# A change to a kernel

A Trainium2 kernel in raw Bass. Each change is traced through the code before it is run; then its result is given, and at the end why.

## The inputs

From the reference program:

~~~python
D_MODEL = 1024
BATCH = 1
SEQ = 512
DEPTH = 2
DEC_BATCH = 8
DEC_SEQ = 8
PAST_LEN = 4096
PAGE_SIZE = 128
CONV_WIDTH = 512
CONV_K = 3
RET_HEADS = 4
RET_DK = 128
RET_DV = 256
RET_QK_WIDTH = RET_HEADS * RET_DK
RET_V_WIDTH = RET_HEADS * RET_DV
RET_CHUNK = 128
MEM_LEN = 256
MEM_HEADS = 4
MEM_HEAD_DIM = 128
MEM_WIDTH = MEM_HEADS * MEM_HEAD_DIM
N_BRANCH = 3
D_FF = 4 * D_MODEL
ROPE_BASE = 10000.0
LN_EPS = 1e-5
GN_EPS = 1e-6
DEEPNORM_ALPHA = (2 * DEPTH) ** 0.25
DEEPNORM_BETA = (8 * DEPTH) ** -0.25
SPLITS = (CONV_WIDTH, CONV_WIDTH, CONV_WIDTH, RET_QK_WIDTH, RET_QK_WIDTH,
          RET_V_WIDTH, RET_V_WIDTH, MEM_WIDTH, N_BRANCH * D_MODEL)
IN_WIDTH = sum(SPLITS)
kernel_name = "hybrid_conv_retention_memory_deepnorm_step"
_drawn_inputs = setup_inputs
def setup_inputs(seed: int = 0) -> dict:
    key = jax.random.key(seed)
    ks = jax.random.split(key, 24)
    f32 = jnp.float32
    nrm = lambda k, shape, scale: jax.random.normal(k, shape, f32) * scale
    return {
        "x_prompt": nrm(ks[0], (BATCH, SEQ, D_MODEL), 1.0),
        "x_sample": nrm(ks[1], (DEC_BATCH, DEC_SEQ, D_MODEL), 1.0),
        "cache_mem_k": nrm(ks[2], (DEPTH, DEC_BATCH, MEM_LEN, MEM_HEADS, MEM_HEAD_DIM), 1.0),
        "cache_mem_v": nrm(ks[3], (DEPTH, DEC_BATCH, MEM_LEN, MEM_HEADS, MEM_HEAD_DIM), 1.0),
        "state_conv": nrm(ks[4], (DEPTH, DEC_BATCH, CONV_K - 1, CONV_WIDTH), 1.0),
        "state_ret": nrm(ks[5], (DEPTH, DEC_BATCH, RET_HEADS, RET_DK, RET_DV), RET_DK ** -0.5),
        "mem_prompt": nrm(ks[6], (BATCH, MEM_LEN, D_MODEL), 1.0),
        "w_in": nrm(ks[7], (DEPTH, D_MODEL, IN_WIDTH), D_MODEL ** -0.5),
        "b_gate": nrm(ks[8], (DEPTH, N_BRANCH * D_MODEL), 0.02),
        "conv_w": nrm(ks[9], (DEPTH, CONV_K, CONV_WIDTH), CONV_K ** -0.5),
        "ret_gn_g": 1.0 + nrm(ks[10], (DEPTH, RET_V_WIDTH), 0.02),
        "w_conv_out": nrm(ks[11], (DEPTH, CONV_WIDTH, D_MODEL), CONV_WIDTH ** -0.5),
        "w_ret_out": nrm(ks[12], (DEPTH, RET_V_WIDTH, D_MODEL), RET_V_WIDTH ** -0.5),
        "w_mem_out": nrm(ks[13], (DEPTH, MEM_WIDTH, D_MODEL), MEM_WIDTH ** -0.5),
        "w_out": nrm(ks[14], (DEPTH, D_MODEL, D_MODEL), DEEPNORM_BETA * D_MODEL ** -0.5),
        "w_mem_kv": nrm(ks[15], (DEPTH, D_MODEL, 2 * MEM_WIDTH), D_MODEL ** -0.5),
        "ln1_g": 1.0 + nrm(ks[16], (DEPTH, D_MODEL), 0.02),
        "ln1_b": nrm(ks[17], (DEPTH, D_MODEL), 0.02),
        "w_up": nrm(ks[18], (DEPTH, D_MODEL, D_FF), D_MODEL ** -0.5),
        "w_down": nrm(ks[19], (DEPTH, D_FF, D_MODEL), DEEPNORM_BETA * D_FF ** -0.5),
        "ln2_g": 1.0 + nrm(ks[20], (DEPTH, D_MODEL), 0.02),
        "ln2_b": nrm(ks[21], (DEPTH, D_MODEL), 0.02),
    }
def setup_inputs(seed=0):
    import zlib
    import numpy as np
    out = dict(_drawn_inputs(seed))
    spreads = {}
    factors = {'b_gate': 8.0, 'ret_gn_g': 8.0}
    for name, (base, spread) in spreads.items():
        noise = np.random.default_rng([zlib.crc32(name.encode()), seed]).standard_normal(out[name].shape)
        drawn = base * np.exp(spread * noise) if base else spread * noise
        out[name] = __import__('jax').numpy.asarray(drawn.astype(out[name].dtype))
    for name, factor in factors.items():
        out[name] = (out[name] * factor).astype(out[name].dtype)
    return out
~~~

## The kernel

This version passes the check below. Parts that the changes do not touch are left out, as marked.

~~~python
import numpy as np
import concourse.bass as bass
from concourse import mybir
F32 = mybir.dt.float32
F32R = mybir.dt.float32r
ALU = mybir.AluOpType
ACT = mybir.ActivationFunctionType
AX = mybir.AxisListType
DEPTH = 2
D = 1024
SEQ, NB, TS = 512, 8, 8
NS = NB * TS
N = NS + SEQ
HALF = N // 2
P = 128
KT = D // P
CW, H, DK, DV, ML = 512, 4, 128, 256, 256
CHUNK = 128
NCH = SEQ // CHUNK
ALPHA = (2 * DEPTH) ** 0.25
LN_EPS, GN_EPS = 1e-5, 1e-6
ATT_SCALE = P ** -0.5
RET_SCALE = DK ** -0.5
LOG_G = [float(np.log1p(-np.exp2(-5.0 - h))) for h in range(H)]
G_CHUNK = [float(np.exp(CHUNK * g)) for g in LOG_G]
G_TS = [float(np.exp(TS * g)) for g in LOG_G]
PAD = NB * (TS + 2) + SEQ + 2
C_CB, C_CC, C_CH, C_RQ, C_MQ, C_GATE = 0, 512, 1024, 1536, 4608, 5120
T_RQK, T_RV, T_RG, T_RO, T_KV, T_MQ, T_CC, T_CH, T_CB = 0, 8, 16, 24, 40, 48, 52, 56, 60
T_AM, T_WO, T_FF, TILES = 64, 96, 104, 168
STATE_RING = 6
GRP = NB // 2
GT = GRP * TS
KV_RING = 5
SHIFT_TILES = 2
LAST_BY_POOL = 3
RING = 4
PIECE = KT * P
K_COS = 0
K_SIN = K_COS + N
K_DMP = K_SIN + N
K_DMS = K_DMP + H * P
K_QDP = K_DMS + H * NS
K_QDS = K_QDP + H * P
K_KDP = K_QDS + H * NS
K_KDS = K_KDP + H
K_ID = K_KDS + H * GRP
K_MEAN = K_ID + P
K_ALL = K_MEAN + P
V_BG, V_GN, V_CONV, V_LG1, V_LB1, V_LG2, V_LB2 = 0, 24, 32, 44, 52, 60, 68
V_ALL = 76
SIDE = [[], [], [], []]
# ... lines 53 to 71 left out
def use(l, bank, tag):
    return l * len(SIDE[bank]) + SIDE[bank].index(tag) + 1
def layers(nc, xT, memT, kT_cache, v_cache, conv_state, ret_state, w_in, w_conv_out, w_ret_out,
# ... lines 75 to 77 left out
    def place(name, shape, dt, offset=None):
        size = 4 * int(np.prod(shape[1:]))
        if offset is None:
            offset, at[0] = at[0], at[0] + (size + 31) // 32 * 32
        return nc.alloc_sbuf_tensor_at(name, shape, dt, offset=offset)
    def here():
        return at[0]
    stage = place("stage", [P, 2, KT, 2 * P], F32)
    w_hi = place("w_hi", [P, RING, PIECE], F32R)
    w_lo = place("w_lo", [P, RING, PIECE], F32R)
    x_hi = place("x_hi", [P, KT, N], F32R)
    x_lo = place("x_lo", [P, KT, N], F32R)
    a_bhi = here()
    b_hi = place("b_hi", [P, KT, N], F32R)
    a_blo = here()
    b_lo = place("b_lo", [P, KT, N], F32R)
# ... lines 94 to 104 left out
    S = place("S", [P, H, DV], F32, a_r + 8192)
    on = place("on", [P, H, DV], F32, a_r + 12288)
    prod = place("prod", [P, 512], F32, a_r + 16384)
    a_g = here()
# ... lines 109 to 114 left out
    def c_at(name, shape, dt, first):
        return place(name, shape, dt, a_c + 4 * first)
# ... lines 117 to 142 left out
    relu = c_at("relu", [P, 2, N], F32, 0)
    relu4 = c_at("relu4", [P, 4, HALF], F32, 0)
    y = c_at("y", [P, KT, N], F32, 2 * N)
    shift = c_at("shift", [P, N], F32, 9728)
    racc, dacc, sqacc, var = (place(n, [P, N], F32, a_g + 4 * N * i)
                              for i, n in enumerate(("racc", "dacc", "sqacc", "var")))
    sq = place("sq", [P, 2, N], F32, a_g + 20 * N)
# ... lines 150 to 167 left out
    per_d = table_sb[:, K_MEAN:K_MEAN + P]
    def const3(first, a, b, p=P):
        return table_sb[0:p, first:first + a * b].rearrange("p (a b) -> p a b", a=a)
    def vcol(i):
        return vec[:, i:i + 1]
# ... lines 173 to 179 left out
    gp = nc.alloc_psum_tensor("gp", [P, 4, 512], F32)
    qb = nc.alloc_psum_tensor("qb", [P, 4, 512], F32)
    def pair(par):
        return gp[:, 2 * par:2 * par + 2, 0:HALF]
    COLS = (slice(0, HALF), slice(HALF, N))
    def halves(ap):
        return ap.rearrange("p (a b) -> p a b", a=2)
    sem = nc.alloc_semaphore
    split_done = sem("split_done")
    tile_done = sem("tile_done")
    pair_free = [sem(f"pair_free{i}") for i in range(2)]
    stage_full = [sem(f"stage_full{i}") for i in range(2)]
    hi_done = sem("hi_done")
# ... lines 193 to 195 left out
    dve_step = sem("dve_step")
# ... lines 197 to 211 left out
    relu_a, hidden_a = sem("relu_a"), sem("hidden_a")
# ... lines 213 to 241 left out
    r_ready, lb1_in = sem("r_ready"), sem("lb1_in")
    y_ready = [sem(f"y_ready{h}") for h in range(2)]
    relu_in = sem("relu_in")
    hid_ready = sem("hid_ready")
    km_out, st_out, tail_out, y_out = sem("km_out"), sem("st_out"), sem("tail_out"), sem("y_out")
    def filled(eng, l, bank, tag):
        eng.wait_ge(side_full[bank], use(l, bank, tag))
    def drained(eng, l, bank, tag):
        eng.wait_ge(side_free[bank], use(l, bank, tag) + 1)
    def tile_is_done(eng, l, t):
        eng.wait_ge(tile_done, l * TILES + t + 1 + RING)
    block_cm = nc.Block()
    block = block_cm.__enter__()
    @block.sync
    def _(sp):
        def load(l, t, half, src):
            sp.wait_ge(split_done, l * TILES + t + 2)
            rows = src.shape[0] * src.shape[1] // P
            sp.dma_start(stage[:, half, 0:rows, :], src.rearrange("l (k p) c -> p (l k) c", p=P)).then_inc(stage_full[half], 16)
        def four(l, t, w, col, rows=slice(0, D)):
            for i in range(2):
                load(l, t + 2 * i, i, w[bass.ds(l, 1), rows, bass.ds(col + i * 2 * P, 2 * P)])
        def x_pair(h, p):
            rows = slice(2 * p * P, (2 * p + 2) * P)
            return dict(out=r[:, 2 * p:2 * p + 2, COLS[h]], in_=xT[rows, COLS[h]].rearrange("(k p) c -> p k c", p=P))
        for q in range(KT):
            rows = slice(q % 4 * 2 * P, (q % 4 + 1) * 2 * P)
            src = w_in[0:1, rows, C_RQ + q // 4 * 2 * P:C_RQ + (q // 4 + 1) * 2 * P]
            sp.dma_start(stage[:, q // 4, q % 4 * 2:q % 4 * 2 + 2, :],
                         src.rearrange("l (k p) c -> p (l k) c", p=P)).then_inc(first_in[q], 16)
        for p in range(KT // 2):
            sp.dma_start(**x_pair(1, p)).then_inc(x_in[1][p], 16)
        sp.dma_start(table_sb[:, 0:K_DMP], table[:, 0:K_DMP]).then_inc(rope_in, 16)
        four(0, 4 + T_RQK, w_in, 512 + C_RQ)
        sp.dma_start(table_sb[:, K_DMP:K_ALL], table[:, K_DMP:K_ALL]).then_inc(table_in, 16)
        for l in range(DEPTH):
            for j in range(2 if l == 0 else 0, 6):
                four(l, j * 4 + T_RQK, w_in, j * 512 + C_RQ)
            for j in range(2):
                four(l, j * 8 + T_RO, w_in, j * 512 + C_GATE + D)
                four(l, j * 8 + T_RO + 4, w_ret_out, j * 512)
            for j in range(2):
                four(l, j * 4 + T_KV, w_mem_kv, j * 512)
            four(l, T_MQ, w_in, C_MQ)
            four(l, T_CC, w_in, C_CC)
            for j in range(2):
                four(l, j * 4 + T_CH, w_in, j * (C_CB - C_CH) + C_CH)
            for br, w in ((0, w_conv_out), (1, w_mem_out)):
                for j in range(4):
                    load(l, j * 4 + T_AM + 16 * br, 0,
                         w_in[bass.ds(l, 1), :, bass.ds(j * 2 * P + C_GATE + 2 * D * br, 2 * P)])
                    load(l, j * 4 + T_AM + 16 * br + 2, 1, w[bass.ds(l, 1), :, bass.ds(j * 2 * P, 2 * P)])
            for j in range(2):
                four(l, j * 4 + T_WO, w_out, j * 512)
            for g in range(4):
                for j in range(2):
                    four(l, g * 16 + j * 4 + T_FF, w_up, g * D + j * 512)
                for j in range(2):
                    four(l, g * 16 + j * 4 + T_FF + 8, w_down, j * 512, bass.ds(g * D, D))
        for h in range(2):
            for k in range(KT):
                sp.wait_ge(y_ready[h], k + 1)
                sp.dma_start(yT[k * P:(k + 1) * P, COLS[h]], y[:, k, COLS[h]]).then_inc(y_out, 16)
        sp.wait_ge(y_out, 32 * KT)
        sp.wait_ge(km_out, 32 * DEPTH)
        sp.wait_ge(st_out, 16 * DEPTH)
        sp.wait_ge(tail_out, 16 * DEPTH)
        for i in range(STATE_RING):
            sp.wait_ge(s_out_done[i], 16 * state_loads(i) * DEPTH)
    @block.gpsimd
    def _(pool):
        pool.sem_inc(split_done, RING)
        def split_four(l, first, rows=(KT, KT), high_made=False):
            n = l * TILES + first
            for s in range(RING):
                pool.wait_ge(tile_done, n + s + 1)
                if s % 2 == 0 and not high_made:
                    pool.wait_ge(stage_full[s // 2], l * (TILES * 4) + first * 4 + 16)
                pool.sem_inc(split_begun, 1)
                nk = rows[s // 2]
                raw = stage[:, s // 2, 0:nk, (s % 2) * P:(s % 2 + 1) * P]
                hi, lo = (w[:, s, 0:nk * P].rearrange("p (k c) -> p k c", k=nk) for w in (w_hi, w_lo))
                if not high_made:
                    nc.gpsimd.tensor_scalar(hi, raw, 1.0, 1.0, ALU.mult, ALU.mult).then_inc(hi_done, 1)
                pool.wait_ge(hi_done, n + s + 1)
                for k in range(0, nk, 2):
                    ins = nc.gpsimd.tensor_tensor(lo[:, k:k + 2, :], raw[:, k:k + 2, :],
                                                  hi[:, k:k + 2, :].bitcast(F32), ALU.subtract)
                ins.then_inc(split_done, 1)
        def layer(l, last):
            with pool.Fori(0, T_KV // RING - 1) as it:
                split_four(l, it * RING + RING)
            with pool.Fori(0, 2) as it:
                split_four(l, it * RING + T_KV, high_made=True)
            with pool.Fori(0, (T_AM - T_MQ) // RING) as it:
                split_four(l, it * RING + T_MQ)
            with pool.Fori(0, (T_WO - T_AM) // RING) as it:
                split_four(l, it * RING + T_AM, rows=(KT, KT // 2))
            with pool.Fori(0, (TILES - T_WO) // RING + 1 - last) as it:
                split_four(l, it * RING + T_WO)
        for q in range(KT):
            pool.wait_ge(first_hi, q + 1)
            for k in (q % 4 * 2, q % 4 * 2 + 1):
                hi, lo = (w[:, q // 4 * 2:q // 4 * 2 + 2, k * P:(k + 1) * P] for w in (w_hi, w_lo))
                ins = nc.gpsimd.tensor_tensor(lo, stage[:, q // 4, k, :].rearrange("p (s c) -> p s c", s=2),
                                              hi.bitcast(F32), ALU.subtract)
            ins.then_inc(first_split, 1)
            if q % 4 == 3:
                pool.wait_ge(first_split, q + 1)
                pool.sem_inc(stage_full[q // 4], 16)
                pool.sem_inc(hi_done, 2)
                pool.sem_inc(split_done, 2)
        with pool.Fori(0, DEPTH - 1) as l:
            layer(l, False)
        layer(DEPTH - 1, True)
        pool.wait_ge(last_mean_in, 1)
        for k in range(LAST_BY_POOL, KT):
            nc.gpsimd.tensor_tensor(r[:, k, COLS[1]], r[:, k, COLS[1]], racc[:, COLS[1]],
                                    ALU.subtract).then_inc(last_centred, 1)
    @block.tensor
    def _(pe):
        mm = nc.tensor.matmul
        pe.sem_inc(tile_done, RING)
        def product(l, t, half_t, i, hi, lo, nk=KT, wait_k=None, within=None):
            pe.wait_ge(split_done, l * TILES + t + 1 + RING)
            pe.wait_ge(pair_free[i % 2], l * (TILES // 2) + half_t + 1)
            n, last = 0, None
            for k in range(nk):
                if wait_k is not None:
                    wait_k(k)
                for w, x in ((w_hi, hi), (w_hi, lo), (w_lo, hi)):
                    for half in range(2):
                        last = mm(gp[:, 2 * (i % 2) + half, 0:HALF], w[:, i % 4, k * P:(k + 1) * P],
                                  x(k, half), start=(n == 0), stop=(n == 3 * nk - 1))
                    n += 1
                if within is not None and k == nk // 2 - 1:
                    within()
            last.then_inc(tile_done, 1)
        def half_product(l, t, part):
            i = t % 2
            if part == 0:
                pe.wait_ge(split_done, l * TILES + t + 1 + RING)
                pe.wait_ge(pair_free[i], l * (TILES // 2) + t // 2 + 1)
            for k in range(part * KT // 2, (part + 1) * KT // 2):
# ... lines 386 to 401 left out
        def four_a(l, t, ks_between):
            if l == 0 and t == T_RQK:
                for two in range(2):
                    pe.wait_ge(pair_free[two], 1)
                    for k in range(KT):
                        pe.wait_ge(first_split, 4 * two + k // 2 + 1)
                        pe.wait_ge(x_ready[0], k + 1)
                        for j in (2 * two, 2 * two + 1):
                            last = half_rows(j, 0, *X, [k])
                            if k == KT - 1:
                                last.then_inc(half_done, 1)
                return
            for j in range(2):
                may_start_a(l, t, j)
            for k in range(KT):
                pe.wait_ge(x_ready[0], x_count(l, t) + k + 1)
                for j in range(2):
                    last = half_rows(j, 0, *X, [k])
                    if k == KT - 1:
                        last.then_inc(half_done, 1)
                if k == KT // 2 - 1:
                    ks_between()
            for j in (2, 3):
                may_start_a(l, t, j)
                half_rows(j, 0, *X, range(KT)).then_inc(half_done, 1)
        def four_b(l, t, bank_free):
            for j in range(2):
                pe.wait_ge(bank_free, l * 4 + j + 1)
            for k in range(KT):
                pe.wait_ge(x_ready[1], x_count(l, t) + k + 1)
                for j in range(2):
                    last = half_rows(j, 1, *X, [k])
                    if k == KT - 1:
                        last.then_inc(tile_done, 1)
            for j in (2, 3):
                pe.wait_ge(bank_free, l * 4 + j + 1)
                half_rows(j, 1, *X, range(KT)).then_inc(tile_done, 1)
        def x_count(l, t):
            return l * 16 + (8 if t >= T_FF else 0)
        def closing_four(l, t, x, hi, lo):
            for j in range(4):
                may_start_a(l, t, j)
                half_rows(j, 0, hi, lo, range(KT)).then_inc(half_done, 1)
            for j in range(4):
                pe.wait_ge(added_a, l * 8 + 4 * x + j + 1)
                last = half_rows(j, 1, hi, lo, range(KT // 2))
                if j == 0:
                    norm_stats(l, x, 0)
                last = half_rows(j, 1, hi, lo, range(KT // 2, KT))
                last.then_inc(tile_done, 1)
        def tiles_of(buf, first=None):
# ... lines 453 to 457 left out
        X = (tiles_of(x_hi), tiles_of(x_lo))
        B = (tiles_of(b_hi), tiles_of(b_lo))
        M = (tiles_of(m_hi), tiles_of(m_lo))
        def take(l, bank, tag):
            pe.wait_ge(side_free[bank], use(l, bank, tag))
        def f32(out, lhsT, rhs, start=True, stop=True, shared=False):
            return mm(out, lhsT, rhs, start=start, stop=stop, **({"skip_group_check": True} if shared else {}))
        def average(bank, rows, start=True, stop=True):
# ... lines 466 to 468 left out
        def norm_shift(l, x):
            pe.wait_ge(shift_sum, l * 2 + x + 1)
            for h in range(2):
                take(l, h, ("shift", x))
                average(h, racc[:, COLS[h]])
        def norm_stats(l, x, h):
            n, cols = l * 2 + x, COLS[h]
            pe.wait_ge(half_sum[h], n + 1)
            take(l, h, ("mean", x))
            average(h, dacc[:, cols], stop=False)
            pe.wait_ge(half_sq_added[h], n * 3 + 3)
            take(l, 2 + h, ("sq", x))
            average(2 + h, sqacc[:, cols], stop=False)
            if h == 0:
                pe.wait_ge(added_a, n * 4 + 4)
            else:
                pe.wait_ge(pair_free[1], l * (TILES // 2) + (T_FF, TILES)[x] // 2 + 1)
            average(h, r[:, KT - 1, cols], start=False)
            pe.wait_ge(half_sq[h], n * 4 + 4)
            average(2 + h, sq[:, (KT - 1) % 2, cols], start=False)
        def transpose(out, in_, p=P):
            return nc.tensor.transpose(out, in_, ident[0:p, 0:p])
        def flip(out, in_, p=P):
            return f32(out, in_, ident[0:p, 0:p])
        for l in range(DEPTH):
# ... lines 494 to 523 left out
            def swish(i, part):
                half_product(l, T_RG + i, part)
            def ret_gate(i, part):
                half_product(l, T_RO + i, part)
# ... lines 528 to 570 left out
            def sample_out(h, g):
                return qb[h * GT:(h + 1) * GT, 2, g * DV:(g + 1) * DV]
# ... lines 573 to 697 left out
            Z = (tiles_of(b_hi, 0), tiles_of(b_lo, 0))
            Y = (tiles_of(b_hi, 4), tiles_of(b_lo, 4))
# ... lines 700 to 812 left out
            for i in range(4):
                product(l, T_WO + i, (T_WO + i) // 2, i, *M,
                        wait_k=(lambda k: pe.wait_ge(m_ready, l * 8 + k + 1)) if i == 0 else None,
                        within=(lambda: norm_shift(l, 0)) if i == SHIFT_TILES else None)
            closing_four(l, T_WO + 4, 0, *M)
            def mlp(g, first=False, last=False):
                if first:
                    four_a(l, T_FF, ks_between=lambda: norm_stats(l, 0, 1))
                    four_b(l, T_FF, relu_a)
                for i in range(4 * first, 8):
                    product(l, g * 16 + T_FF + i, g * 8 + (T_FF + i) // 2, i, *X)
                for i in range(4 if last else 8):
                    product(l, g * 16 + T_FF + 8 + i, g * 8 + (T_FF + 8 + i) // 2, i, *B,
                            wait_k=(lambda k: pe.wait_ge(hid_ready, l * 32 + g * 8 + k + 1 + 2)) if i == 0 else None,
                            within=(lambda: norm_shift(l, 1)) if last and i == SHIFT_TILES else None)
                if last:
                    closing_four(l, TILES - 4, 1, *B)
            mlp(0, first=True)
            with pe.Fori(1, 3) as g:
                mlp(g)
            mlp(3, last=True)
            if l == DEPTH - 1:
                norm_stats(l, 1, 1)
    @block.scalar
    def _(act):
        act_fn = nc.scalar.activation
        for p in range(KT // 2):
            rows = slice(2 * p * P, (2 * p + 2) * P)
            act.dma_start(r[:, 2 * p:2 * p + 2, COLS[0]],
                          xT[rows, COLS[0]].rearrange("(k p) c -> p k c", p=P)).then_inc(x_in[0][p], 16)
        for q in range(KT):
            act.wait_ge(first_in[q], 16)
            hi = w_hi[:, q // 4 * 2:q // 4 * 2 + 2, q % 4 * 2 * P:(q % 4 + 1) * 2 * P]
            act_fn(hi.rearrange("p s (k c) -> p k s c", k=2),
                   stage[:, q // 4, q % 4 * 2:q % 4 * 2 + 2, :].rearrange("p k (s c) -> p k s c", s=2),
                   ACT.Copy).then_inc(first_hi, 1)
        def free_pair(ins, i):
            ins.then_inc(pair_free[i % 2], 1)
# ... lines 851 to 854 left out
        for l in range(DEPTH):
# ... lines 856 to 859 left out
            def rot_first_half(l, j):
                act.wait_ge(half_done, l * 16 + j + 1)
                act.wait_ge(rot_done, l * 8 + 2)
                turn(l, j, lambda p: gp[p, j, 0:HALF], rot4[:, j]).then_inc(rot_a, 1)
            if l == 0:
                for j in range(4):
# ... lines 866 to 1075 left out
            def norm(x, start_next):
# ... lines 1077 to 1130 left out
                if last:
                    act_fn(racc[:, COLS[1]], qb[:, 1, 0:HALF], ACT.Copy).then_inc(last_mean_in, 1)
                root_of(1)
                if last:
# ... lines 1135 to 1146 left out
            def relu_first_half(j):
                act.wait_ge(half_done, l * 16 + 8 + j + 1)
                act.wait_ge(hid_ready, l * 32 + 2)
                act_fn(relu4[:, j, :], gp[:, j, 0:HALF], ACT.Relu).then_inc(relu_a, 1)
            act_fn(lb1_scaled[:, :], vec[:, V_LB1:V_LB1 + KT], ACT.Copy, scale=ALPHA).then_inc(lb1_in, 1)
            norm(0, relu_first_half)
            def residual(k):
                if k == 0:
                    act.wait_ge(lb1_in, l + 1)
                for h in range(2):
                    act.wait_ge(x_ready[h], l * 16 + 8 + k + 1)
                act_fn(r[:, k, :], r[:, k, :], ACT.Identity, bias=lb1_scaled[:, k:k + 1], scale=ALPHA).then_inc(r_ready, 1)
            def relu_tile(g, i):
                tile_is_done(act, l, g * 16 + T_FF + i)
                act.wait_ge(hid_ready, l * 32 + g * 8 + i + 1)
                act_fn(halves(relu[:, i % 2, :]), pair(i % 2), ACT.Relu).then_inc(relu_in, 1)
                act.wait_ge(relu_in, l * 32 + g * 8 + i + 1)
                act.sem_inc(pair_free[i % 2], 1)
            for j in range(4):
                tile_is_done(act, l, T_FF + j)
                act.wait_ge(hidden_a, l * 4 + j + 1)
                act_fn(relu4[:, j, :], gp[:, j, 0:HALF], ACT.Relu).then_inc(relu_in, 1)
                act.wait_ge(relu_in, l * 32 + j + 1)
                act.sem_inc(pair_free[j // 2], 1)
            for i in range(4, 8):
                residual(2 * i - 8)
                residual(2 * i - 7)
                relu_tile(0, i)
            with act.Fori(1, 4) as g:
                for i in range(8):
                    relu_tile(g, i)
            norm(1, (lambda j: rot_first_half(l + 1, j)) if l < DEPTH - 1 else (lambda j: None))
    @block.vector
    def _(dve):
        vec_ = nc.vector
        steps = [0]
        def link(ins):
            steps[0] += 1
            ins.then_inc(dve_step, 1)
            dve.wait_ge(dve_step, steps[0])
        def split(hi, lo, x):
            link(vec_.tensor_copy(hi, x))
            return vec_.tensor_tensor(lo, x, hi.bitcast(F32), ALU.subtract)
# ... lines 1190 to 1195 left out
        for h in range(2):
            for k in range(KT):
                if k % 2 == 0:
                    dve.wait_ge(x_in[h][k // 2], 16)
                split(x_hi[:, k, COLS[h]], x_lo[:, k, COLS[h]], r[:, k, COLS[h]]).then_inc(x_ready[h], 1)
        dve.wait_ge(rope_in, 16)
        for h in range(2):
            dve.wait_ge(x_ready[h], 8)
        for l in range(DEPTH):
# ... lines 1205 to 1407 left out
            def scores(b0):
                return qb[:, b0:b0 + 2, :].rearrange("p a (b c) -> p (a b) c", b=2)
# ... lines 1410 to 1491 left out
                def less_shift(m):
                    return vec_.tensor_tensor(r[:, m, :], r[:, m, :], shift[:, :], ALU.subtract)
                def add_sum(k, cols=slice(0, N)):
                    return vec_.tensor_tensor(dacc[:, cols], dacc[:, cols], r[:, k, cols], ALU.add)
# ... lines 1496 to 1632 left out
            def merged_ahead(m):
                dve.wait_ge(scaled_in, l * 8 + m + 1)
                link(vec_.scalar_tensor_tensor(r[:, m, :], x_lo[:, m, :].bitcast(F32), ALPHA, r[:, m, :], ALU.mult, ALU.add))
            dve.wait_ge(m_ready, l * 8 + 8)
            norm(0, merged_ahead)
            def group(g, first_step, first=False, last=False):
                n = [0]
                def glink(ins):
                    n[0] += 1
                    ins.then_inc(dve_step, 1)
                    dve.wait_ge(dve_step, first_step + n[0])
                def hidden(i, t, cols):
                    glink(vec_.tensor_tensor(t, t, t, ALU.mult))
                    glink(vec_.tensor_copy(b_hi[:, i, cols], t))
                    return vec_.tensor_tensor(b_lo[:, i, cols], t, b_hi[:, i, cols].bitcast(F32), ALU.subtract)
                if first:
                    for j in range(4):
                        dve.wait_ge(relu_a, l * 4 + j + 1)
                        hidden(j, relu4[:, j, :], COLS[0]).then_inc(hidden_a, 1)
                    for j in range(4):
                        dve.wait_ge(relu_in, l * 32 + j + 1)
                        hidden(j, relu4[:, j, :], COLS[1]).then_inc(hid_ready, 1)
                for i in range(4 * first, 8):
                    dve.wait_ge(relu_in, l * 32 + g * 8 + i + 1)
                    hidden(i, relu[:, i % 2, :], slice(0, N)).then_inc(hid_ready, 1)
                if first:
                    dve.wait_ge(r_ready, l * 8 + 8)
                if not last:
                    for m in range(KT):
                        tile_is_done(dve, l, g * 16 + T_FF + 8 + m)
                        vec_.tensor_tensor(halves(r[:, m, :]), halves(r[:, m, :]), pair(m % 2),
                                           ALU.add).then_inc(pair_free[m % 2], 1)
                return n[0]
            base = steps[0] + group(0, steps[0], first=True)
            with dve.Fori(1, 3) as g:
                per = group(g, g * 16 + (base - 16))
                assert per == 16
            steps[0] = base + 2 * per
            steps[0] += group(3, steps[0], last=True)
            norm(1, lambda m: None)
            if l < DEPTH - 1:
                for h in range(2):
                    dve.wait_ge(x_ready[h], l * 16 + 24)
    block_cm.__exit__(None, None, None)
def state_loads(slot):
    return len(range(slot, NB, STATE_RING))
def kv_loads(slot):
    return len(range(slot, 2 * NB, KV_RING))
def shape_table():
    t = np.zeros((P, K_ALL), np.float32)
    pos = np.concatenate([np.tile(4096 + np.arange(TS), NB), np.arange(SEQ)]).astype(np.float32)
# ... lines 1684 to 1703 left out
def kernel(**inputs):
# ... lines 1705 to 1708 left out
    def columns(x):
        return x.reshape(DEPTH, -1, P).transpose(0, 2, 1)
    ins = {
        "xT": c(np.concatenate([a["x_sample"].reshape(NS, D), a["x_prompt"].reshape(SEQ, D)]).T),
        "memT": c(a["mem_prompt"].reshape(ML, D).T),
        "kT_cache": c(a["cache_mem_k"].transpose(0, 1, 4, 3, 2).reshape(DEPTH, NB, P, H * ML)),
        "v_cache": c(a["cache_mem_v"].reshape(DEPTH, NB, ML, CW)),
        "conv_state": c(a["state_conv"].reshape(DEPTH, NB, 2, 4, P).transpose(0, 4, 3, 1, 2).reshape(DEPTH, P, 64)),
# ... lines 1717 to 1719 left out
        ins[w] = c(a[w])
# ... lines 1721 to 1727 left out
    args = [nc.dram_tensor(f"in_{n}", x.shape, F32, kind="ExternalInput").ap() for n, x in ins.items()]
    args += [nc.dram_tensor(f"out_{n}", s, F32, kind="ExternalOutput").ap() for n, s in outs.items()]
# ... lines 1730 to 1740 left out
~~~

## The check

Each version is built for the chip and then run in the instruction-level simulator with its race detector on. The run must end, and the outputs must be finite and agree with the reference within bounds. A version can fail by a data race, a semaphore race, a deadlock, NaN or inf, wrong values, a read of memory that it has not written, or a refusal by the build. The simulator fills memory that was never written with NaN and refuses most reads of bytes that still belong to an earlier tile. The race detector takes semaphore waits and drains, with what follows from them, as order. Queue order serves between TensorE's matmuls and transposes, except in the row-tile case below; on another engine it does not order a compute instruction's write after an earlier compute instruction's read, whatever the distance. It also counts as data races, when nothing orders them, two engines on one PSUM bank and 32-partition quadrant, reads included; two matmuls from different row tiles of one tiling mode into one bank and quadrant; and two Pool instructions in which different Q7 cores both read or both write the same 16 partitions, the cores being counted from each operand's start partition. A wait on an engine's compute instruction covers its earlier compute instructions. Most reads of SBUF or PSUM bytes last written under another tensor's name are refused, padding included.

## Change 1, to the kernel above

~~~diff
--- before.py
+++ after.py
@@ -29,6 +29,7 @@
 T_RQK, T_RV, T_RG, T_RO, T_KV, T_MQ, T_CC, T_CH, T_CB = 0, 8, 16, 24, 40, 48, 52, 56, 60
 T_AM, T_WO, T_FF, TILES = 64, 96, 104, 168
 STATE_RING = 6
+SEVEN = ((0, 0), (1, 0), (None, 1), (None, 2), (1, 1), (None, 3), (None, 4))
 GRP = NB // 2
 GT = GRP * TS
 KV_RING = 5
@@ -143,6 +144,12 @@
     relu = c_at("relu", [P, 2, N], F32, 0)
     relu4 = c_at("relu4", [P, 4, HALF], F32, 0)
     y = c_at("y", [P, KT, N], F32, 2 * N)
+    s_hi = c_at("s_hi", [P, 4, 4, HALF], F32R, 2 * N)
+    s_lo = c_at("s_lo", [P, 4, 4, HALF], F32R, 2 * N + 16 * HALF)
+    x_sum = c_at("x_sum", [P, 2, N], F32, 2 * N + 32 * HALF)
+    s_raw = place("s_raw", [P, 4, HALF], F32, a_g)
+    part = place("part", [P, 4, HALF], F32, a_g + 4 * 4 * HALF)
+    relu_odd = place("relu_odd", [P, 2, N], F32, a_g + 4 * 8 * HALF)
     shift = c_at("shift", [P, N], F32, 9728)
     racc, dacc, sqacc, var = (place(n, [P, N], F32, a_g + 4 * N * i)
                               for i, n in enumerate(("racc", "dacc", "sqacc", "var")))
@@ -242,6 +249,11 @@
     r_ready, lb1_in = sem("r_ready"), sem("lb1_in")
     y_ready = [sem(f"y_ready{h}") for h in range(2)]
     relu_in = sem("relu_in")
+    s_made, s_high, s_split = sem("s_made"), sem("s_high"), sem("s_split")
+    b12_in, t_made, t_high, t_split = sem("b12_in"), sem("t_made"), sem("t_high"), sem("t_split")
+    raw_high, raw_split = sem("raw_high"), sem("raw_split")
+    prod_done, part_in, quarter_made = sem("prod_done"), sem("part_in"), sem("quarter_made")
+    act_made, act_high = sem("act_made"), sem("act_high")
     hid_ready = sem("hid_ready")
     km_out, st_out, tail_out, y_out = sem("km_out"), sem("st_out"), sem("tail_out"), sem("y_out")
     def filled(eng, l, bank, tag):
@@ -250,6 +262,24 @@
         eng.wait_ge(side_free[bank], use(l, bank, tag) + 1)
     def tile_is_done(eng, l, t):
         eng.wait_ge(tile_done, l * TILES + t + 1 + RING)
+    def pair_no(l, g, p):
+        return (l * 3 + g - 1) * 4 + p
+    def seven_slot(w, n):
+        return w[:, n // 2, n % 2 * 4 * P:(n % 2 + 1) * 4 * P].rearrange("p (k c) -> p k c", k=4)
+    def quarter(p, k_half, column):
+        return stage[:, p % 2, 4 * k_half:4 * k_half + 4, column * P:(column + 1) * P]
+    def pair_landed(eng, l, g, p):
+        t = T_FF + 16 * g + 2 * p
+        eng.wait_ge(stage_full[p % 2], l * (TILES * 4) + (t - t % 4) * 4 + 16)
+    def seven_free(eng, l, g, p, n):
+        if p == 0:
+            tile_is_done(eng, l, T_FF + 16 * g - 4 + n // 2)
+        else:
+            eng.wait_ge(prod_done, 7 * pair_no(l, g, p - 1) + n + 1)
+    def t_sum(i):
+        return qb[:, i, :].rearrange("p (k c) -> p k c", k=4)
+    def relu_of(p):
+        return (relu, relu_odd)[p % 2]
     block_cm = nc.Block()
     block = block_cm.__enter__()
     @block.sync
@@ -311,10 +341,16 @@
     @block.gpsimd
     def _(pool):
         pool.sem_inc(split_done, RING)
-        def split_four(l, first, rows=(KT, KT), high_made=False):
+        def split_four(l, first, rows=(KT, KT), high_made=False, behind=None):
             n = l * TILES + first
             for s in range(RING):
-                pool.wait_ge(tile_done, n + s + 1)
+                if behind is None:
+                    pool.wait_ge(tile_done, n + s + 1)
+                else:
+                    pool.wait_ge(prod_done, 7 * behind[1] + min(2 * s + 2, 7))
+                    if s == 1:
+                        for i in (1, 0):
+                            hidden_low(l, behind[0], 2, i)
                 if s % 2 == 0 and not high_made:
                     pool.wait_ge(stage_full[s // 2], l * (TILES * 4) + first * 4 + 16)
                 pool.sem_inc(split_begun, 1)
@@ -328,6 +364,20 @@
                     ins = nc.gpsimd.tensor_tensor(lo[:, k:k + 2, :], raw[:, k:k + 2, :],
                                                   hi[:, k:k + 2, :].bitcast(F32), ALU.subtract)
                 ins.then_inc(split_done, 1)
+        def raw_low(l, g, p, i):
+            n = (0, 1, 4)[i]
+            q = pair_no(l, g, p)
+            raw = quarter(p, *SEVEN[n])
+            hi, lo = seven_slot(w_hi, n), seven_slot(w_lo, n)
+            pool.wait_ge(raw_high, 3 * q + i + 1)
+            for k in (0, 2):
+                ins = nc.gpsimd.tensor_tensor(lo[:, k:k + 2, :], raw[:, k:k + 2, :], hi[:, k:k + 2, :].bitcast(F32),
+                                              ALU.subtract)
+            ins.then_inc(raw_split, 1)
+        def hidden_low(l, g, p, i):
+            pool.wait_ge(act_high, 2 * pair_no(l, g, p) + 2 - i)
+            nc.gpsimd.tensor_tensor(b_lo[:, 2 * p + i, :], relu_of(p)[:, i, :], b_hi[:, 2 * p + i, :].bitcast(F32),
+                                    ALU.subtract).then_inc(hid_ready, 1)
         def layer(l, last):
             with pool.Fori(0, T_KV // RING - 1) as it:
                 split_four(l, it * RING + RING)
@@ -337,8 +387,25 @@
                 split_four(l, it * RING + T_MQ)
             with pool.Fori(0, (T_WO - T_AM) // RING) as it:
                 split_four(l, it * RING + T_AM, rows=(KT, KT // 2))
-            with pool.Fori(0, (TILES - T_WO) // RING + 1 - last) as it:
+            with pool.Fori(0, (T_FF + 16 - T_WO) // RING) as it:
                 split_four(l, it * RING + T_WO)
+            for g in range(1, 4):
+                for p in range(4):
+                    raw_low(l, g, p, 0)
+                    if p >= 2:
+                        hidden_low(l, g, p - 2, 1)
+                    raw_low(l, g, p, 1)
+                    if p >= 2:
+                        hidden_low(l, g, p - 2, 0)
+                    raw_low(l, g, p, 2)
+                    pool.wait_ge(raw_split, 3 * pair_no(l, g, p) + 3)
+                    pool.wait_ge(t_made, 4 * pair_no(l, g, p) + 4)
+                    pool.sem_inc(hi_done, 2)
+                    pool.sem_inc(split_done, 2)
+                split_four(l, T_FF + 16 * g + 8, behind=(g, pair_no(l, g, 3)))
+                split_four(l, T_FF + 16 * g + 12)
+            if not last:
+                split_four(l, TILES)
         for q in range(KT):
             pool.wait_ge(first_hi, q + 1)
             for k in (q % 4 * 2, q % 4 * 2 + 1):
@@ -351,9 +418,8 @@
                 pool.sem_inc(stage_full[q // 4], 16)
                 pool.sem_inc(hi_done, 2)
                 pool.sem_inc(split_done, 2)
-        with pool.Fori(0, DEPTH - 1) as l:
-            layer(l, False)
-        layer(DEPTH - 1, True)
+        for l in range(DEPTH):
+            layer(l, l == DEPTH - 1)
         pool.wait_ge(last_mean_in, 1)
         for k in range(LAST_BY_POOL, KT):
             nc.gpsimd.tensor_tensor(r[:, k, COLS[1]], r[:, k, COLS[1]], racc[:, COLS[1]],
@@ -815,22 +881,62 @@
                         wait_k=(lambda k: pe.wait_ge(m_ready, l * 8 + k + 1)) if i == 0 else None,
                         within=(lambda: norm_shift(l, 0)) if i == SHIFT_TILES else None)
             closing_four(l, T_WO + 4, 0, *M)
+            def seven_products(g, p):
+                q, half_t = pair_no(l, g, p), (T_FF + 16 * g + 2 * p) // 2
+                a, b, c = (0, 3)[p % 2], 2, 1
+                def rows_of(k_half, half):
+                    return [[x[:, 4 * k_half + k, COLS[half]] for k in range(4)] for x in (x_hi, x_lo)]
+                def rows_sum(i):
+                    return [[x[:, i, k, :] for k in range(4)] for x in (s_hi, s_lo)]
+                def one(n, bank, rows, start):
+                    hi, lo = rows
+                    for k in range(4):
+                        for m, (w, x) in enumerate(((w_hi, hi), (w_hi, lo), (w_lo, hi))):
+                            last = mm(gp[:, bank, 0:HALF], seven_slot(w, n)[:, k, :], x[k], start=(start and k == m == 0),
+                                      stop=(k == 3 and m == 2), **({} if start else {"skip_group_check": True}))
+                    last.then_inc(prod_done, 1)
+                pe.wait_ge(raw_split, 3 * q + 1)
+                pe.wait_ge(pair_free[0], l * (TILES // 2) + half_t + 1)
+                one(0, a, rows_of(0, 0), True)
+                pe.wait_ge(raw_split, 3 * q + 2)
+                pe.wait_ge(pair_free[1], l * (TILES // 2) + half_t + 1)
+                one(1, b, rows_of(1, 0), True)
+                pe.wait_ge(t_split, 4 * q + 1)
+                one(2, c, rows_sum(0), True)
+                pe.wait_ge(t_split, 4 * q + 2)
+                pe.wait_ge(part_in, 4 * q + 1)
+                one(3, a, rows_sum(1), False)
+                pe.wait_ge(raw_split, 3 * q + 3)
+                pe.wait_ge(part_in, 4 * q + 2)
+                one(4, c, rows_sum(3), False)
+                pe.wait_ge(t_split, 4 * q + 3)
+                pe.wait_ge(part_in, 4 * q + 3)
+                one(5, a, rows_sum(2), False)
+                pe.wait_ge(t_split, 4 * q + 4)
+                pe.wait_ge(quarter_made, 4 * q + 1)
+                one(6, b, rows_of(1, 1), True)
+                pe.sem_inc(tile_done, 2)
             def mlp(g, first=False, last=False):
                 if first:
                     four_a(l, T_FF, ks_between=lambda: norm_stats(l, 0, 1))
                     four_b(l, T_FF, relu_a)
-                for i in range(4 * first, 8):
-                    product(l, g * 16 + T_FF + i, g * 8 + (T_FF + i) // 2, i, *X)
+                    for i in range(4, 8):
+                        product(l, T_FF + i, (T_FF + i) // 2, i, *X)
+                else:
+                    if g == 1:
+                        pe.wait_ge(s_split, l * 4 + 4)
+                    for p in range(4):
+                        seven_products(g, p)
                 for i in range(4 if last else 8):
                     product(l, g * 16 + T_FF + 8 + i, g * 8 + (T_FF + 8 + i) // 2, i, *B,
-                            wait_k=(lambda k: pe.wait_ge(hid_ready, l * 32 + g * 8 + k + 1 + 2)) if i == 0 else None,
+                            wait_k=(lambda k: pe.wait_ge(hid_ready, l * 32 + g * 8 + (k + 1 if first else k // 2 * 2 + 2)
+                                                         + 2)) if i == 0 else None,
                             within=(lambda: norm_shift(l, 1)) if last and i == SHIFT_TILES else None)
                 if last:
                     closing_four(l, TILES - 4, 1, *B)
             mlp(0, first=True)
-            with pe.Fori(1, 3) as g:
-                mlp(g)
-            mlp(3, last=True)
+            for g in range(1, 4):
+                mlp(g, last=(g == 3))
             if l == DEPTH - 1:
                 norm_stats(l, 1, 1)
     @block.scalar
@@ -1158,23 +1264,78 @@
                 act_fn(r[:, k, :], r[:, k, :], ACT.Identity, bias=lb1_scaled[:, k:k + 1], scale=ALPHA).then_inc(r_ready, 1)
             def relu_tile(g, i):
                 tile_is_done(act, l, g * 16 + T_FF + i)
-                act.wait_ge(hid_ready, l * 32 + g * 8 + i + 1)
+                act.wait_ge(hid_ready, l * 32 + i + 1)
                 act_fn(halves(relu[:, i % 2, :]), pair(i % 2), ACT.Relu).then_inc(relu_in, 1)
-                act.wait_ge(relu_in, l * 32 + g * 8 + i + 1)
+                act.wait_ge(relu_in, l * 8 + i + 1)
                 act.sem_inc(pair_free[i % 2], 1)
             for j in range(4):
                 tile_is_done(act, l, T_FF + j)
                 act.wait_ge(hidden_a, l * 4 + j + 1)
                 act_fn(relu4[:, j, :], gp[:, j, 0:HALF], ACT.Relu).then_inc(relu_in, 1)
-                act.wait_ge(relu_in, l * 32 + j + 1)
+                act.wait_ge(relu_in, l * 8 + j + 1)
                 act.sem_inc(pair_free[j // 2], 1)
             for i in range(4, 8):
                 residual(2 * i - 8)
                 residual(2 * i - 7)
                 relu_tile(0, i)
-            with act.Fori(1, 4) as g:
-                for i in range(8):
-                    relu_tile(g, i)
+            for k in range(4):
+                act.wait_ge(s_made, l * 4 + k + 1)
+                if k:
+                    act.wait_ge(s_split, l * 4 + k)
+                act_fn(s_hi[:, :, k, :], s_raw[:, :, :], ACT.Copy).then_inc(s_high, 1)
+            def raw_to_bank(g, p):
+                q = pair_no(l, g, p)
+                pair_landed(act, l, g, p)
+                if q:
+                    act.wait_ge(t_split, 4 * q - 1)
+                act_fn(t_sum(2), quarter(p, 0, 1), ACT.Copy).then_inc(b12_in, 1)
+            def seven_high(g, p, n):
+                q = pair_no(l, g, p)
+                seven_free(act, l, g, p, n)
+                k_half, i = SEVEN[n]
+                if k_half is not None:
+                    act_fn(seven_slot(w_hi, n), quarter(p, k_half, i), ACT.Copy).then_inc(raw_high, 1)
+                else:
+                    act.wait_ge(t_made, 4 * q + i)
+                    act_fn(seven_slot(w_hi, n), t_sum((0, 1, 2, 3)[i - 1]), ACT.Copy).then_inc(t_high, 1)
+            def keep_part(q, n, bank, i):
+                act.wait_ge(prod_done, 7 * q + n + 1)
+                if q:
+                    act.wait_ge(quarter_made, 4 * (q - 1) + 4)
+                act_fn(part[:, i, :], gp[:, bank, 0:HALF], ACT.Copy).then_inc(part_in, 1)
+            def hidden_high(g, p, i):
+                q = pair_no(l, g, p)
+                act.wait_ge(act_made, 2 * q + 2 - i)
+                act_fn(b_hi[:, 2 * p + i, :], relu_of(p)[:, i, :], ACT.Copy).then_inc(act_high, 1)
+            for g in range(1, 4):
+                raw_to_bank(g, 0)
+                for n in range(7):
+                    seven_high(g, 0, n)
+                for p in range(4):
+                    q, a, more = pair_no(l, g, p), (0, 3)[p % 2], p < 3
+                    if more:
+                        raw_to_bank(g, p + 1)
+                    keep_part(q, 0, a, 0)
+                    if more:
+                        seven_high(g, p + 1, 0)
+                    if p:
+                        hidden_high(g, p - 1, 0)
+                    if more:
+                        seven_high(g, p + 1, 1)
+                    keep_part(q, 2, 1, 1)
+                    if more:
+                        seven_high(g, p + 1, 2)
+                    keep_part(q, 3, a, 2)
+                    if more:
+                        seven_high(g, p + 1, 3)
+                        seven_high(g, p + 1, 4)
+                    keep_part(q, 5, a, 3)
+                    if more:
+                        seven_high(g, p + 1, 5)
+                    hidden_high(g, p, 1)
+                    if more:
+                        seven_high(g, p + 1, 6)
+                hidden_high(g, 3, 0)
             norm(1, (lambda j: rot_first_half(l + 1, j)) if l < DEPTH - 1 else (lambda j: None))
     @block.vector
     def _(dve):
@@ -1635,40 +1796,122 @@
                 link(vec_.scalar_tensor_tensor(r[:, m, :], x_lo[:, m, :].bitcast(F32), ALPHA, r[:, m, :], ALU.mult, ALU.add))
             dve.wait_ge(m_ready, l * 8 + 8)
             norm(0, merged_ahead)
-            def group(g, first_step, first=False, last=False):
-                n = [0]
-                def glink(ins):
-                    n[0] += 1
-                    ins.then_inc(dve_step, 1)
-                    dve.wait_ge(dve_step, first_step + n[0])
-                def hidden(i, t, cols):
-                    glink(vec_.tensor_tensor(t, t, t, ALU.mult))
-                    glink(vec_.tensor_copy(b_hi[:, i, cols], t))
-                    return vec_.tensor_tensor(b_lo[:, i, cols], t, b_hi[:, i, cols].bitcast(F32), ALU.subtract)
-                if first:
-                    for j in range(4):
-                        dve.wait_ge(relu_a, l * 4 + j + 1)
-                        hidden(j, relu4[:, j, :], COLS[0]).then_inc(hidden_a, 1)
-                    for j in range(4):
-                        dve.wait_ge(relu_in, l * 32 + j + 1)
-                        hidden(j, relu4[:, j, :], COLS[1]).then_inc(hid_ready, 1)
-                for i in range(4 * first, 8):
-                    dve.wait_ge(relu_in, l * 32 + g * 8 + i + 1)
-                    hidden(i, relu[:, i % 2, :], slice(0, N)).then_inc(hid_ready, 1)
-                if first:
-                    dve.wait_ge(r_ready, l * 8 + 8)
-                if not last:
+            def hidden(i, t, cols):
+                link(vec_.tensor_tensor(t, t, t, ALU.mult))
+                link(vec_.tensor_copy(b_hi[:, i, cols], t))
+                return vec_.tensor_tensor(b_lo[:, i, cols], t, b_hi[:, i, cols].bitcast(F32), ALU.subtract)
+            def down(g, m):
+                tile_is_done(dve, l, g * 16 + T_FF + 8 + m)
+                vec_.tensor_tensor(halves(r[:, m, :]), halves(r[:, m, :]), pair(m % 2),
+                                   ALU.add).then_inc(pair_free[m % 2], 1)
+            def row_sums(k):
+                for i in range(2):
+                    ins = vec_.tensor_tensor(x_sum[:, i, :], x_hi[:, 4 * i + k, :].bitcast(F32),
+                                             x_lo[:, 4 * i + k, :].bitcast(F32), ALU.add)
+                link(ins)
+                (a11, a12), (a21, a22) = ([x_sum[:, i, COLS[h]] for i in range(2)] for h in range(2))
+                link(vec_.tensor_tensor(s_raw[:, 0, :], a21, a22, ALU.add))
+                vec_.tensor_tensor(s_raw[:, 2, :], a11, a21, ALU.subtract)
+                link(vec_.tensor_tensor(s_raw[:, 1, :], s_raw[:, 0, :], a11, ALU.subtract))
+                vec_.tensor_tensor(s_raw[:, 3, :], a12, s_raw[:, 1, :], ALU.subtract).then_inc(s_made, 1)
+            def row_sums_low(k):
+                dve.wait_ge(s_high, l * 4 + k + 1)
+                vec_.tensor_tensor(s_lo[:, :, k, :], s_raw[:, :, :], s_hi[:, :, k, :].bitcast(F32),
+                                   ALU.subtract).then_inc(s_split, 1)
+                dve.wait_ge(s_split, l * 4 + k + 1)
+            def weight_sum(g, p, i):
+                q = pair_no(l, g, p)
+                minus = vec_.tensor_tensor
+                if i == 1:
+                    pair_landed(dve, l, g, p)
+                    dve.wait_ge(b12_in, q + 1)
+                    ins = minus(t_sum(0), t_sum(2), quarter(p, 0, 0), ALU.subtract)
+                elif i == 2:
+                    ins = minus(t_sum(1), quarter(p, 1, 1), t_sum(0), ALU.subtract)
+                elif i == 3:
+                    ins = minus(t_sum(2), quarter(p, 1, 1), t_sum(2), ALU.subtract)
+                else:
+                    ins = minus(t_sum(3), quarter(p, 1, 0), t_sum(1), ALU.subtract)
+                ins.then_inc(t_made, 1)
+                dve.wait_ge(t_made, 4 * q + i)
+            def sum_low(g, p, i):
+                q, n = pair_no(l, g, p), (2, 3, 5, 6)[i - 1]
+                dve.wait_ge(t_high, 4 * q + i)
+                vec_.tensor_tensor(seven_slot(w_lo, n), t_sum(i - 1), seven_slot(w_hi, n).bitcast(F32),
+                                   ALU.subtract).then_inc(t_split, 1)
+            def quarter_out(g, p, which):
+                q = pair_no(l, g, p)
+                t, a = relu_of(p), (0, 3)[p % 2]
+                n, parts, i, bank, column, half = ((2, 1, 0, 2, 0, 0), (5, 3, 2, 1, 1, 0),
+                                                   (6, 4, 1, a, 1, 1), (7, 4, 3, 2, 0, 1))[which]
+                if which == 0:
+                    dve.wait_ge(hid_ready, l * 32 + g * 8 + max(2 * p - 2, 0) + 2)
+                dve.wait_ge(prod_done, 7 * q + n)
+                dve.wait_ge(part_in, 4 * q + parts)
+                vec_.tensor_tensor(t[:, column, COLS[half]], part[:, i, :], gp[:, bank, 0:HALF],
+                                   ALU.add).then_inc(quarter_made, 1)
+                dve.wait_ge(quarter_made, 4 * q + which + 1)
+                if which % 2:
+                    dve.sem_inc(pair_free[which // 2], 1)
+            def squared(p, i):
+                t = relu_of(p)[:, i, :]
+                vec_.scalar_tensor_tensor(t, t, 0.0, t, ALU.max, ALU.mult).then_inc(act_made, 1)
+            def up_projection(g):
+                for p in range(4):
+                    more = p < 3
+                    if more:
+                        weight_sum(g, p + 1, 1)
+                    quarter_out(g, p, 0)
+                    if more:
+                        sum_low(g, p + 1, 1)
+                        weight_sum(g, p + 1, 2)
+                        weight_sum(g, p + 1, 3)
+                        sum_low(g, p + 1, 2)
+                        weight_sum(g, p + 1, 4)
+                    quarter_out(g, p, 1)
+                    quarter_out(g, p, 2)
+                    squared(p, 1)
+                    if more:
+                        sum_low(g, p + 1, 3)
+                    quarter_out(g, p, 3)
+                    squared(p, 0)
+                    if more:
+                        sum_low(g, p + 1, 4)
+                dve.wait_ge(hid_ready, l * 32 + g * 8 + 6 + 2)
+                for i in (1, 0):
+                    dve.wait_ge(act_high, 2 * pair_no(l, g, 3) + 2 - i)
+                    vec_.tensor_tensor(b_lo[:, 6 + i, :], relu_odd[:, i, :], b_hi[:, 6 + i, :].bitcast(F32),
+                                       ALU.subtract).then_inc(hid_ready, 1)
+            for j in range(4):
+                dve.wait_ge(relu_a, l * 4 + j + 1)
+                hidden(j, relu4[:, j, :], COLS[0]).then_inc(hidden_a, 1)
+            for j in range(4):
+                dve.wait_ge(relu_in, l * 8 + j + 1)
+                hidden(j, relu4[:, j, :], COLS[1]).then_inc(hid_ready, 1)
+            for i in range(4, 8):
+                dve.wait_ge(relu_in, l * 8 + i + 1)
+                hidden(i, relu[:, i % 2, :], slice(0, N)).then_inc(hid_ready, 1)
+            dve.wait_ge(r_ready, l * 8 + 8)
+            for g in range(4):
+                if g:
+                    up_projection(g)
+                if g < 3:
                     for m in range(KT):
-                        tile_is_done(dve, l, g * 16 + T_FF + 8 + m)
-                        vec_.tensor_tensor(halves(r[:, m, :]), halves(r[:, m, :]), pair(m % 2),
-                                           ALU.add).then_inc(pair_free[m % 2], 1)
-                return n[0]
-            base = steps[0] + group(0, steps[0], first=True)
-            with dve.Fori(1, 3) as g:
-                per = group(g, g * 16 + (base - 16))
-                assert per == 16
-            steps[0] = base + 2 * per
-            steps[0] += group(3, steps[0], last=True)
+                        down(g, m)
+                        if g == 0 and m < 4:
+                            row_sums(m)
+                            row_sums_low(m)
+                        if m == 4:
+                            weight_sum(g + 1, 0, 1)
+                        elif m == 5:
+                            sum_low(g + 1, 0, 1)
+                            weight_sum(g + 1, 0, 2)
+                            weight_sum(g + 1, 0, 3)
+                            sum_low(g + 1, 0, 2)
+                            weight_sum(g + 1, 0, 4)
+                        elif m == 6:
+                            sum_low(g + 1, 0, 3)
+                    sum_low(g + 1, 0, 4)
             norm(1, lambda m: None)
             if l < DEPTH - 1:
                 for h in range(2):
~~~

### Trace

1. Hunks in order.
- `SEVEN` is a new index list.
- New SBUF names: `s_hi`, `s_lo`, `x_sum` in region c, and `s_raw`, `part`, `relu_odd` in region g.
- New semaphores, and the helpers `pair_no`, `seven_slot`, `quarter`, `pair_landed`, `seven_free`, `t_sum` (the qb banks) and `relu_of`.
- Pool: `split_four` gains `behind`; `raw_low` and `hidden_low` are new; groups 1 to 3 of the up projection no longer go through `split_four`; the layer loop is unrolled.
- PE: `seven_products` on gp banks 0 to 3, `prod_done`, and `pe.sem_inc(tile_done, 2)`.
- ACT: `relu_in` counts 8 a layer; row-sum highs, weight highs, `keep_part`, `hidden_high`.
- DVE: `row_sums`, `weight_sum`, `sum_low`, `quarter_out`, `squared`; the step counting is now flat.

2. Is the algebra right? Take A = x (half, k half) and B = w (k half, column).
- The row sums are S1=a21+a22, S2=S1-a11, S3=a11-a21, S4=a12-S2.
- The weight sums are T1=B12-B11, T2=B22-T1, T3=B22-B12, and B21-T2.
- n0+n1 gives C11. Bank a holds P1, then P1+P6, then +P7. Bank c holds P5, then P5+P3. Bank b is restarted with A22(B21-T2).
- The `quarter_out` table adds part0+b, part2+c, part1+a, part3+b into (0,h0), (1,h0), (1,h1), (0,h1). These are C11, C12, C22 and C21, so the values are right.
- `squared` gives max(t,0)*t, as before.

3. Are the gp banks overwritten early?
- n3 waits `part_in` 4q+1, n4 waits 4q+2, n5 waits 4q+3, and n6 waits `quarter_made` 4q+1.
- For p=1, bank 3 was freed by the `pair_free[1]` wait of p=0. For p=2, bank 0 was last read in `quarter_out(0,2)`, before the `pair_free[1]` that n1 of p=1 awaited.
- For the down product after p=3, banks 0 and 1 follow `pair_free[0]`, and banks 2 and 3 follow `pair_free[1]`.
- n3 to n5 use start=False on a bank whose bits their own group's first matmul set; by the Trainium skill's PSUM page they add. This closes.

4. Are the qb banks shared by ACT and DVE at once?
- `raw_to_bank` waits `t_split` 4q-1, the third low part of the previous pair, which itself followed `t_high`.
- Bank 0: `sum_low` 1 waits `t_high`, then `weight_sum` 2 reads it. Bank 1: `weight_sum` 4 comes after `sum_low` 2, which waited `t_high` 2. Bank 3 is read by DVE only after `t_high` 4.
- Each DVE instruction has one PSUM input, which the Trainium skill's PSUM page requires. Each output into PSUM is fp32.
- PE returns to qb in `norm_shift(l,1)`, after it waited the last `t_split`. This closes.

5. Space and aliases.
- `s_hi` covers floats 1152 to 5760 of c, exactly `y`. `s_lo` runs to 10368, over `shift` at 9728 to 10304, which is rewritten only after the last seven-product. `x_sum` ends at 11520.
- `relu_odd` covers g bytes 9216 to 13824 and meets `sq` at 11520. The DVE low parts of pair 3 precede its additions into r. The bodies of `half_square` and `norm` are left out.
- The cache loads that may use region c are left out too.

6. Are stage and the weight slots reused safely?
- `split_done` rises by 2 only after `raw_split` 3q+3 and `t_made` 4q+4, which cover Pool, ACT and DVE reads of the quarters.
- Slot n is freed by `prod_done` 7(q-1)+n+1, or for p=0 by down tile 4+n//2.
- In `behind`, s=0..3 waits products 2, 4, 6, 7, matching slots n=2s and 2s+1.

7. `tile_done` by `pe.sem_inc` is not a matmul completion. Can a reader be misled? The next readers, `split_four(+12)` and `tile_is_done` of the down tiles, each need at least one product increment attached to a matmul. Before the `sem_inc` PE passed `part_in` waits, so the previous group's increments had landed. This closes.

8. Do the hidden counts agree? Pool lows pairs 0 and 1 in the loop and pair 2 in `split_four` at s=1; DVE lows pair 3 after `hid_ready` +6+2. That makes 8 a group and 32 a layer. `quarter_out(p,0)` waits 2p-2 more, so the relu buffer of p-2 is free. PE waits in twos, because column 1 comes first.

9. Is there a cycle in one up projection, with p=0 and p+1=1?
- ACT: raw to bank, keep 0, highs 0 and 1, keep 2, high 2 (`t_made` 1 is already issued), keep 3, highs 3 and 4, keep 5, high 5, hidden 1, high 6.
- DVE: sum 1, out 0, low 1, sums 2 and 3, low 2, sum 4, outs 1 and 2, square, low 3, out 3, square, low 4.
- PE's n6 needs `t_split` 4q+4, given an iteration earlier. Pool at p=2 needs `act_high` from ACT's p=0 and p=1.
- For group 1, DVE at m=5 needs `t_high` 1, whose slot needs down tile 5, already done. No cycle here.

10. The counters that every tile once raised: `hi_done` gets 2 a pair and `split_done` gets 2 a pair. `split_begun` is raised by `pool.sem_inc(split_begun, 1)` inside `split_four`. Of these, the replaced Pool block of groups 1 to 3 raises only `hi_done` and `split_done` for its up tiles.
- Before: layer 0 ran `split_four` on tiles 4 to 171, 168 increments.
- After: 3 x 8 = 24 are missing, leaving 144.

11. Does the deficit matter? The T_KV tiles have `high_made=True`: Pool does `pool.wait_ge(hi_done, n + s + 1)` for a high part made on another engine. That engine may wait for `split_begun`, though no printed use of it other than this increment exists. Any waiter on it is among the left-out lines, and the diff changes no wait on it.
- If that wait counts `l * TILES` as every neighbour does, layer 0 is unaffected, since the missing increments come after its T_KV tiles.
- In layer 1 the first T_KV tile brings 144+36+1 = 181 where 168+37 = 205 would be wanted. Pool then stands at `hi_done` for that tile, so no later `split_four` can raise the count. The maker of the high part and Pool would wait for each other.

12. Weighing: the arithmetic, banks, slots and the other counts close. The one printed imbalance is the 24 missing `split_begun` increments a layer, whose effect would be a certain stop in layer 1 on every schedule, though any waiting line is unseen. The riskiest access otherwise is the qb banks shared by ACT and DVE, closed by `t_high` and `t_split`. The forecast is a hang at layer 1's memory key and value tiles, held with moderate confidence.

Verdict before the run: it deadlocks (chance of passing: 36 in 100).

### Result

The version passed the check. It also gave the right result on a Trainium2 chip.

## Why change 1 passed

A near version failed with a semaphore race:

~~~text
SemaphoreRace: DVE (I-20924) increments semaphore 227:hid_ready from 16 to 17 and is not ordered after PE (I-7636)'s wait for it >= 16, which can be met by Pool (I-897) (incremented it to 15), Pool (I-899) (incremented it to 16) and also by Pool (I-897) (incremented it to 15) and this update: on hardware the wait may pass after either.
~~~

From that version to this one:

~~~diff
--- before.py
+++ after.py
@@ -1878,4 +1878,5 @@
                     if more:
                         sum_low(g, p + 1, 4)
+                dve.wait_ge(hid_ready, l * 32 + g * 8 + 6 + 2)
                 for i in (1, 0):
                     dve.wait_ge(act_high, 2 * pair_no(l, g, 3) + 2 - i)
~~~

The fragile place is `hid_ready` in groups 1 to 3. Before the change, every printed increment after group 0 came from DVE. Now Pool's `hidden_low` raises it for pairs 0 to 2, and DVE raises it for pair 3.

In layer 0, group 1, the count starts at 10, counting the offset of 2. PE waits for `k // 2 * 2 + 2` more, which is 12, 14, 16 and 18. Pool's two low parts of pair 2 must supply 15 and 16.

The near version lacks `dve.wait_ge(hid_ready, l * 32 + g * 8 + 6 + 2)`. DVE's pair 3 subtraction then waits only for `act_high`, which says nothing about Pool's pair 2; the earlier wait in `quarter_out(g, 3, 0)` covers pairs 0 and 1 alone. The message names this case: PE's wait for 16 can be met by Pool I-897 and I-899, or by Pool I-897 and DVE's I-20924. In the second case PE could read `b_lo` of a pair 2 tile before Pool wrote it. That outcome was not run.

With the line, DVE cannot raise the count until Pool has brought it to 16, so 15 and 16 are Pool's alone. The check lists a semaphore race among its failures without defining it; the rule is read from the message.

The trace in hindsight. Steps 11 and 12 went wrong. Step 10's recount of 168 against 144 `split_begun` increments holds, but step 11 added "If that wait counts `l * TILES` as every neighbour does". No printed line waits on `split_begun`, so the hang rested on an assumed formula, and the run shows that the deficit stops nothing. The printed lines gave only an increment count, which proves no unmet wait.

Step 8 cited the deciding wait ("DVE lows pair 3 after `hid_ready` +6+2") but only to total the increments. It did not ask whether PE's wait for 16 could be met by DVE in place of Pool. The two printed increments, in `hidden_low` and at the end of `up_projection`, with PE's thresholds in twos, show that this wait is what keeps the count unambiguous. Step 12 then named the qb banks as the riskiest access, which the near version does not bear out. The passing version does have the deficit named as a fault, harmlessly in this run.

To carry over. When a change splits the increments of one counting semaphore between two engines, check for each intermediate threshold that the second engine cannot increment until either the first engine's share has arrived or the wait itself has passed. A changed total of increments proves a deadlock only against a wait whose threshold is known.
